# A change to a kernel

A Trainium2 kernel in raw Bass. Each change is traced through the code before it is run; then its result is given, and at the end why.

## The inputs

From the reference program:

~~~python
D_MODEL = 1024
BATCH = 1
SEQ = 512
DEPTH = 1
CHUNK = 64
HEAD_DIM = 64
SB_HEADS = 8
FOX_HEADS = 8
SB_WIDTH = SB_HEADS * HEAD_DIM
FOX_WIDTH = FOX_HEADS * HEAD_DIM
MIX_WIDTH = SB_WIDTH + FOX_WIDTH
FFN_HIDDEN = 2816
Q_BLOCK = 128
N_SUBLAYERS = 3
EPS = 1e-6
IN_COLS = 3 * SB_WIDTH + 4 * FOX_WIDTH + FOX_HEADS
kernel_name = 'hybrid_stickbreak_forgetting_macaron_block'
_drawn_inputs = setup_inputs
def setup_inputs(seed: int = 0) -> dict:
    key = jax.random.key(seed)
    ks = jax.random.split(key, 24)
    f32 = jnp.float32
    def nrm(k, shape, s):
        return jax.random.normal(k, shape, f32) * s
    def gain(k, shape):
        return 1.0 + 0.05 * jax.random.normal(k, shape, f32)
    d = D_MODEL
    return {
        'x': jax.random.normal(ks[0], (BATCH, SEQ, d), f32),
        'c': jax.random.normal(ks[1], (BATCH, d), f32),
        'w_ada': nrm(ks[2], (DEPTH, d, 3 * N_SUBLAYERS * d), 0.5 * d ** -0.5),
        'b_ada': nrm(ks[3], (DEPTH, 3 * N_SUBLAYERS * d), 0.02),
        'g_ffn1': gain(ks[4], (DEPTH, d)),
        'w_ffn1_up': nrm(ks[5], (DEPTH, d, 2 * FFN_HIDDEN), d ** -0.5),
        'w_ffn1_down': nrm(ks[6], (DEPTH, FFN_HIDDEN, d), FFN_HIDDEN ** -0.5),
        'g_mix': gain(ks[7], (DEPTH, d)),
        'w_in': nrm(ks[8], (DEPTH, d, IN_COLS), d ** -0.5),
        'b_forget': 2.0 + 0.5 * jax.random.normal(ks[9], (DEPTH, FOX_HEADS), f32),
        'g_fox_q': gain(ks[10], (DEPTH, HEAD_DIM)),
        'g_fox_k': gain(ks[11], (DEPTH, HEAD_DIM)),
        'g_sb_out': gain(ks[12], (DEPTH, SB_WIDTH)),
        'g_fox_out': gain(ks[13], (DEPTH, FOX_WIDTH)),
        'w_out': nrm(ks[14], (DEPTH, MIX_WIDTH, d), MIX_WIDTH ** -0.5),
        'g_ffn2': gain(ks[15], (DEPTH, d)),
        'w_ffn2_up': nrm(ks[16], (DEPTH, d, 2 * FFN_HIDDEN), d ** -0.5),
        'w_ffn2_down': nrm(ks[17], (DEPTH, FFN_HIDDEN, d), FFN_HIDDEN ** -0.5),
        'g_final': gain(ks[18], (d,)),
    }
def setup_inputs(seed=0):
    import zlib
    import numpy as np
    out = dict(_drawn_inputs(seed))
    spreads = {}
    factors = {'g_ffn1': 7.599,
     'g_mix': 3.992,
     'g_fox_q': 8.0,
     'g_fox_k': 8.0,
     'g_sb_out': 27.889,
     'g_fox_out': 42.478,
     'g_ffn2': 7.903}
    for name, (base, spread) in spreads.items():
        noise = np.random.default_rng([zlib.crc32(name.encode()), seed]).standard_normal(out[name].shape)
        drawn = base * np.exp(spread * noise) if base else spread * noise
        out[name] = __import__('jax').numpy.asarray(drawn.astype(out[name].dtype))
    for name, factor in factors.items():
        out[name] = (out[name] * factor).astype(out[name].dtype)
    return out
~~~

## The kernel

This version passes the check below. Parts that the changes do not touch are left out, as marked.

~~~python
from contextlib import ExitStack
import concourse.bass as bass
from concourse import mybir
ALU = mybir.AluOpType
ACT = mybir.ActivationFunctionType
F32 = mybir.dt.float32
F32R = mybir.dt.float32r
BF16 = mybir.dt.bfloat16
AX_X = mybir.AxisListType.X
EXP_LN_SET = "natural_log_exp_and_others"
P = 128
SEQ = 512
TB = SEQ // P
D = 1024
KC = D // P
FFN = 2816
FC = FFN // P
HD = 64
# ... lines 19 to 31 stand in the diff
N_MIX = 4 * 2 + 2 * JOBS + (JOBS - SBJ)
T_OUT = T_MIX + N_MIX
T_UP2 = T_OUT + KC
T_DOWN2 = T_UP2 + 2 * FC
N_TILES = T_DOWN2 + 2 * len(NAT_PARTS)
RAW = 4
SPLIT = 2
UNITS = (
# ... lines 40 to 47 left out
def chunks():
# ... lines 49 to 56 left out
    assert tile == T_MIX + N_MIX
# ... lines 58 to 63 stand in the diff
    array = {"proj": 12, "scores": 4, "values": 4, "turn": 2}
    spent, since = [0], {}
# ... lines 66 to 70 left out
    def move(force=False):
        if not chains or (chains[0][0][0] == "stat" and not force and spent[0] - since["chain"] < LAG):
            return
        stage = chains[0].pop(0)
# ... lines 75 to 81 left out
    def tick(force=False):
# ... lines 83 to 91 left out
    queue = [(c, part, half) for c, chunk in enumerate(CHUNKS)
             for part in range(2 if chunk[0] == "v" else 1) for half in range(2)]
    at_start = 8
    total = len(queue)
    def unread():
        return ([c for _, c in evacs]
                + [norms[chain[0][1]][2] for chain in chains
                   if norms[chain[0][1]][2] is not None and chain[0][0] != "part"])
# ... lines 100 to 105 stand in the diff
                return False
            while any(set(banks_of(c)) & set(banks_of(x)) for x in unread()):
                tick(True)
        queue.pop(0)
        emit("proj", tile + part, c, half)
        if half == 1:
            splits.append(("split", tile + part + SPLIT))
            if kind != "v" or part == 1:
                if kind in "qk" and n >= SBJ:
                    head_norm(kind, n, c)
                else:
                    evacs.append(("evac", c))
        return True
    def made_first(j):
        return ([("evac", c) for c, chunk in enumerate(CHUNKS) if chunk[0] in "qk" and chunk[1] == j < SBJ]
                + [("part", m) for m, norm in enumerate(norms) if norm[0] in "qk" and norm[1] == j])
# ... lines 122 to 127 stand in the diff
        split()
# ... lines 129 to 131 left out
    for p, (j, u) in enumerate(units):
        before = units[p - 1] if p else None
        due = min(total, at_start + PACE * (p + 1) // 10)
        while u == 0 and any(step in made_first(j) for step in evacs + [chain[-1] for chain in chains]):
            tick(True)
        emit("scores", j, u)
# ... lines 138 to 144 stand in the diff
        if u == 1 and j:
# ... lines 146 to 175 left out
):
    ctx = ExitStack()
    with ctx:
        def sem(name):
            return ctx.enter_context(nc.semaphore(name))
# ... lines 181 to 187 left out
        def at(name, shape, dt, offset):
            return nc.alloc_sbuf_tensor_at(name, shape, dt, offset=slab_base + offset)
        def keep(name, shape, dt=F32):
            t = at(name, shape, dt, top[0])
            top[0] += size(shape, dt)
            return t
        slab_base = nc.sbuf_base - 207 * 1024
        xT = keep("xT", [P, KC, SEQ])
        w_raw = keep("w_raw", [P, RAW, WS])
        w_hi = keep("w_hi", [P, SPLIT, WS], F32R)
        w_lo = keep("w_lo", [P, SPLIT, WS], F32R)
        ident = keep("ident", [P, P])
        ident_bf = keep("ident_bf", [P, P], BF16)
        mask_strict = keep("mask_strict", [P, P], BF16)
        mask_causal = keep("mask_causal", [P, P], BF16)
        pair_mean = keep("pair_mean", [P, P])
        ones = keep("ones", [P, 1])
# ... lines 205 to 211 stand in the diff
        cond = keep("cond", [P, KC])
# ... lines 213 to 215 left out
        tmp_a = keep("tmp_a", [P, 2, SEQ])
        tmp_b = keep("tmp_b", [P, 2, SEQ])
        ssum = keep("ssum", [P, SEQ])
        rstd = keep("rstd", [P, SEQ])
        h_offset = top[0]
        h_hi = keep("h_hi", [P, KC, SEQ], F32R)
        h_lo = keep("h_lo", [P, KC, SEQ], F32R)
        region = top[0]
        hid_hi = at("hid_hi", [P, FC, SEQ], F32R, region)
        hid_lo = at("hid_lo", [P, FC, SEQ], F32R, region + FC * SEQ * 4)
        ada_w = at("ada_w", [P, 2, KC, P], F32, region + 2 * FC * SEQ * 4)
# ... lines 227 to 232 stand in the diff
        diag = at("diag", [P, KC, P], F32, h_offset + (TB + 2) * D * 4)
# ... lines 234 to 248 left out
        wf_hi = at("wf_hi", [P, KC, P], F32R, beyond)
        wf_lo = at("wf_lo", [P, KC, P], F32R, beyond + 3 * SEQ * 4)
# ... lines 251 to 256 stand in the diff
        ada_in = [sem("ada_loaded0"), sem("ada_loaded1")]
        gfin_in = sem("gfin_in")
        consts = sem("consts")
        w_hi_done, w_lo_done, w_used = sem("w_hi_done"), sem("w_lo_done"), sem("w_used")
        vec_turned, vec_cols = sem("vec_turned"), sem("vec_cols")
        cond_ready = sem("cond_ready")
        x_turned = sem("x_turned")
# ... lines 264 to 271 stand in the diff
        wf_split, wf_split_hi, f_logit, f_act, f_dve = (
            sem("wf_split"), sem("wf_split_hi"), sem("f_logit"), sem("f_act"), sem("f_dve"))
        chunk_hi, qk_ready, v_ready = (
            sem("chunk_hi"), sem("qk_ready"), sem("v_ready"))
# ... lines 276 to 287 left out
        out_acc, gacc_done, diag_done, row_done, row_copied = (
            sem("out_acc"), sem("gacc_done"), sem("diag_done"), sem("row_done"), sem("row_copied"))
# ... lines 290 to 297 left out
        ada_v = w_ada.rearrange("o (k p) n -> (o p) k n", p=P)
        def col(row, n=1):
            return vcol[:, row:row + n]
        R_BADA, R_G = 0, (NADA, NADA + KC, NADA + 2 * KC)
        R_GO = NADA + 3 * KC
        R_C = R_GO + JOBS
        R_GQ, R_GK = R_C + KC, R_C + KC + 1
        def tile8(buf, slot, k=KC):
            return buf[:, slot, 0:WS].rearrange("p (k n) -> p k n", k=KC)[:, 0:k, :]
# ... lines 307 to 310 left out
        def turned(u):
# ... lines 312 to 314 left out
                return [(u // 3, slice(2, 9, 3), slice(0, 3)), (u // 3, slice(0, 1), slice(3, 4))]
# ... lines 316 to 321 stand in the diff
            what, n, _, _ = CHUNKS[ci]
# ... lines 323 to 344 left out
        def _(pool):
            g = nc.gpsimd
            made = [0]
            def link(ins):
                made[0] += 1
                ins.then_inc(consts, 1)
                pool.wait_ge(consts, made[0])
# ... lines 352 to 373 stand in the diff
                g.memset(part.bitcast(F32), 0.0).then_inc(mix_zero, 1)
                pool.wait_ge(mix_zero, n + 1)
        @block.sync
        def _(sp):
            def load_w(t, slot, dst, src, first=False):
                if not first:
                    sp.wait_ge(w_lo_done, t - RAW + 1)
                sp.dma_start(dst, src).then_inc(w_in_sem[slot], 16)
            def load_up(ffn, base, f, j, first=False):
# ... lines 383 to 392 stand in the diff
                                   (g_ffn2, R_G[2], KC), (g_sb_out, R_GO, SBJ), (g_fox_out, R_GO + SBJ, SBJ),
                                   (c, R_C, KC)):
                sp.dma_start(vecs[row:row + rows, :], src.rearrange("o (r p) -> (o r) p", p=P)).then_inc(vec_in, 16)
                n += 1
            for src, row in ((g_fox_q, R_GQ), (g_fox_k, R_GK)):
                for h in range(2):
# ... lines 399 to 417 stand in the diff
                for j in range(2):
                    load_up(0, T_UP1, 2 * i + j, j)
                    for s in range(2):
                        load_ada(ADA0 + 4 * i + 2 * j + s, s)
            with sp.Fori(0, 2) as i:
                for j in range(4):
                    for part, (k0, nk) in enumerate(DOWN_PARTS):
                        t = T_DOWN1 + 3 * j + part
# ... lines 426 to 458 left out
        def _(pe):
            mm = nc.tensor.matmul
            def three(dst, wh, wl, xh, xl, start, stop, skip=False):
                mm(dst, wh, xh, start=start, stop=False, skip_group_check=skip)
                mm(dst, wh, xl, start=False, stop=False, skip_group_check=skip)
# ... lines 464 to 511 stand in the diff
                        pe.wait_ge(hid_f32, hid0 + f - 1)
                    for k in range(KC):
                        last = three(bank[2 * half + j][:], tile8(w_hi, half)[:, k, :], tile8(w_lo, half)[:, k, :],
# ... lines 515 to 528 stand in the diff
                    n = 4 * i + j
                    pe.wait_ge(x_upd, n + KC - 1)
                    for part, (k0, nk) in enumerate(DOWN_PARTS):
                        t = T_DOWN1 + 3 * j + part
                        split_ready(12 * i + t)
                        for k in range(nk):
                            last = three(bank[j % 2][:], tile8(w_hi, t % 2)[:, k, :], tile8(w_lo, t % 2)[:, k, :],
                                         hid_hi[:, k0 + k, :], hid_lo[:, k0 + k, :],
                                         part == 0 and k == 0, k0 + k == FC - 1)
# ... lines 538 to 545 stand in the diff
                pe.wait_ge(h_done, KC + k + 1)
# ... lines 547 to 651 left out
            with pe.Fori(0, KC // 4) as i:
                for j in range(4):
                    n = 4 * i + j
                    pe.wait_ge(x_upd, n + 2 * KC - 1)
                    split_ready(n + T_OUT)
                    for k in range(KC):
                        last = three(bank[j % 2][:], tile8(w_hi, j % 2)[:, k, :], tile8(w_lo, j % 2)[:, k, :],
# ... lines 659 to 665 stand in the diff
                last = mm(bank[4 + k // 4][:, (k % 4) * P:(k % 4 + 1) * P], ones[:, 0:1].broadcast_to([P, P]),
# ... lines 667 to 692 left out
        def _(act):
            a = nc.scalar.activation
            def split_hi(t, slot=None, raw=None, gate_used=True):
                s = t % SPLIT if slot is None else slot
                r = t % RAW if raw is None else raw
                act.wait_ge(w_in_sem[r], turns(t, r))
                if gate_used:
                    act.wait_ge(*(tile_used(t - SPLIT) if isinstance(t, int) else (w_used, t - SPLIT + 1)))
                a(w_hi[:, s, :], w_raw[:, r, :], ACT.Copy).then_inc(w_hi_done, 1)
# ... lines 702 to 708 stand in the diff
            for k in range(KC):
                act.wait_ge(x_turned, k + 1)
# ... lines 711 to 744 stand in the diff
                    split_hi(t + SPLIT, half, (2 * j + half + SPLIT) % RAW)
# ... lines 746 to 758 stand in the diff
            ffn_up(T_UP1, 0, True)
            with act.Fori(0, 2) as i:
                for j in range(4):
                    for part in range(3):
                        t = T_DOWN1 + 3 * j + part
# ... lines 764 to 776 stand in the diff
            f_z, f_e = ssum[0:JOBS, :], nrm[0:JOBS, :]
            a(f_z, bank[5][0:JOBS, :], ACT.Identity, bias=b_f[:]).then_inc(f_act, 1)
# ... lines 779 to 896 left out
            with act.Fori(0, KC // 4) as i:
                for j in range(4):
# ... lines 899 to 905 stand in the diff
# ... lines 906 to 938 left out
        def _(dve):
            v = nc.vector
            def split_lo(t, slot=None, raw=None):
                s = t % SPLIT if slot is None else slot
                r = t % RAW if raw is None else raw
                dve.wait_ge(w_hi_done, t + 1)
                v.tensor_tensor(w_lo[:, s, :], w_raw[:, r, :], w_hi[:, s, :].bitcast(F32), ALU.subtract)\
                    .then_inc(w_lo_done, 1)
            def add_square(n, j):
# ... lines 948 to 1038 stand in the diff
                    for part in range(3):
# ... lines 1040 to 1044 left out
                    dve.wait_ge(w_used, 12 * i + T_DOWN1 + 3 * j + 3)
                    v.scalar_tensor_tensor(xT[:, bass.ds(n, 1), :], bank[j % 2][:].rearrange("p (o s) -> p o s", o=1),
# ... lines 1047 to 1055 stand in the diff
            f_z, f_e = ssum[0:JOBS, :], nrm[0:JOBS, :]
# ... lines 1057 to 1065 left out
            for step in STEPS:
# ... lines 1067 to 1174 left out
                elif kind == "unload":
# ... lines 1176 to 1178 left out
                    for h, dst, src in turned(u):
                        last = v.tensor_tensor(pt_lo[:, h, dst, :], blocks(bank[4 + unit % 2], src),
# ... lines 1181 to 1189 stand in the diff
                    split_lo(n + T_OUT + SPLIT, j % SPLIT, (j + SPLIT) % RAW)
                    dve.wait_ge(w_used, n + T_OUT + 1)
                    v.scalar_tensor_tensor(xT[:, bass.ds(n, 1), :], bank[j % 2][:].rearrange("p (o s) -> p o s", o=1),
# ... lines 1193 to 1201 stand in the diff
            v.tensor_scalar(gate[:], ada[:, g2:g2 + KC], 0.5, None, ALU.mult).then_inc(scaled, 1)
            dve.wait_ge(scaled, 1)
            dve.wait_ge(w_used, T_DOWN2)
# ... lines 1205 to 1255 left out
~~~

## The check

Each version is built for the chip and then run in the instruction-level simulator with its race detector on. The run must end, and the outputs must be finite and agree with the reference within bounds. A version can fail by a data race, a semaphore race, a deadlock, NaN or inf, wrong values, a read of memory that it has not written, or a refusal by the build. The simulator fills memory that was never written with NaN and refuses most reads of bytes that still belong to an earlier tile. The race detector takes semaphore waits and drains, with what follows from them, as order. Queue order serves between TensorE's matmuls and transposes, except in the row-tile case below; on another engine it does not order a compute instruction's write after an earlier compute instruction's read, whatever the distance. It also counts as data races, when nothing orders them, two engines on one PSUM bank and 32-partition quadrant, reads included; two matmuls from different row tiles of one tiling mode into one bank and quadrant; and two Pool instructions in which different Q7 cores both read or both write the same 16 partitions, the cores being counted from each operand's start partition. A wait on an engine's compute instruction covers its earlier compute instructions. Most reads of SBUF or PSUM bytes last written under another tensor's name are refused, padding included.

## Change 1, to the kernel above

~~~diff
--- before.py
+++ after.py
@@ -19,13 +19,15 @@
 JOBS = 8
 SBJ = 4
 EPS = 1e-6
-N_CONSTS = 17
+N_IDENT, N_CONSTS = 2, 15
 NEG = -(2.0 ** 126)
 WS = 1024
 DOWN_PARTS = ((0, 8), (8, 8), (16, 6))
 NAT_PARTS = ((0, 2), (2, 2), (4, 1), (5, 1)) + tuple((k, 2) for k in range(6, 22, 2))
 NADA = 9 * KC
 ADA0 = 2 * KC
+ADA_ROLE = "GDP" * 5 + "G"
+ADA_SUMS = [p for p in range(ADA0) if ADA_ROLE[p] != "P"]
 T_UP1 = 0
 T_DOWN1 = T_UP1 + 2 * FC
 T_MIX = T_DOWN1 + 3 * KC
@@ -58,6 +60,7 @@
     return out
 CHUNKS = chunks()
 PACE = 14
+BEHIND = 3
 LAG = 6
 def mixer_steps():
     steps, norms, chains, evacs, splits = [], [], [], [], []
@@ -100,6 +103,8 @@
     def proj(force=True):
         c, part, half = queue[0]
         kind, n, _, tile = CHUNKS[c]
+        if half == 0 and not force and spent[0] - since.get(("tile", tile + part), -LAG) < LAG:
+            return False
         if part == half == 0:
             if not force and (any(set(banks_of(c)) & set(banks_of(x)) for x in unread())
                               or any(spent[0] - since.get(b, -LAG) < LAG for b in banks_of(c))):
@@ -122,6 +127,7 @@
     def split():
         for step in splits:
             emit(*step)
+            since["tile", step[1]] = spent[0]
         splits.clear()
     for _ in range(at_start):
         proj()
@@ -138,7 +144,7 @@
         emit("prep", j, u)
         move()
         if total - len(queue) < due:
-            proj()
+            proj(total - len(queue) < due - BEHIND)
         decays = u == 4 and SBJ <= j + 1 < JOBS
         if decays:
             emit("decay", j + 1, 0)
@@ -205,7 +211,6 @@
         rowsel_f = keep("rowsel_f", [HD, JOBS])
         rowsel = keep("rowsel", [HD, JOBS], F32R)
         vcol = keep("vcol", [P, P])
-        ada_raw = keep("ada_raw", [P, NADA])
         ada = keep("ada", [P, NADA])
         amp = keep("amp", [P, KC])
         gate = keep("gate", [P, KC])
@@ -227,6 +232,10 @@
         ada_acc = at("ada_acc", [P, 2, P], F32, region + 2 * FC * SEQ * 4 + 2 * D * 4)
         x_nat = at("x_nat", [P, TB, D], F32, region)
         vecs = at("vecs", [P, P], F32, region + TB * D * 4)
+        ada_first = at("ada_first", [P, ADA0 - 4, KC, P], F32, region + TB * D * 4 + 512)
+        w2_hi = at("w2_hi", [P, SPLIT, WS], F32R, region + TB * D * 4 + 512 + (ADA0 - 4) * D * 4)
+        w2_lo = at("w2_lo", [P, SPLIT, WS], F32R, region + TB * D * 4 + 512 + (ADA0 - 2) * D * 4)
+        assert TB * D * 4 + 512 + ADA0 * D * 4 <= 2 * FC * SEQ * 4
         x2_nat = at("x2_nat", [P, TB, D], F32, h_offset)
         gate_row = at("gate_row", [P, D], F32, h_offset + TB * D * 4)
         gfin_row = at("gfin_row", [P, D], F32, h_offset + (TB + 1) * D * 4)
@@ -251,6 +260,11 @@
         wf_raw = at("wf_raw", [P, KC, JOBS], F32, beyond + 5 * SEQ * 4)
         assert top[0] <= 207 * 1024 and region + 2 * FC * SEQ * 4 + 2 * D * 4 + P * 8 <= 207 * 1024, top
         bank = [ctx.enter_context(nc.psum_tensor(f"bank{i}", [P, SEQ], F32)) for i in range(8)]
+        wf_zero = sem("wf_zero")
+        ada_first_in = [sem(f"ada_first_in{p}") for p in range(ADA0)]
+        amp_done = sem("amp_done")
+        sq_summed, rowsel_done = sem("sq_summed"), sem("rowsel_done")
+        ada_prod_dve, ada_prod_pool = sem("ada_prod_dve"), sem("ada_prod_pool")
         vec_zero, vec_in, fbias_in, wf_in = sem("vec_zero"), sem("vec_in"), sem("fbias_in"), sem("wf_in")
         x_in = [sem("x_in0"), sem("x_in1")]
         w_in_sem = [sem(f"w_loaded{i}") for i in range(RAW)]
@@ -264,8 +278,7 @@
         x_upd, sq_done, sq_added = sem("x_upd"), sem("sq_done"), sem("sq_added")
         sum_done, ln_done, rstd_done = sem("sum_done"), sem("ln_done"), sem("rstd_done")
         xn_done, h_full, h_hi_done, h_done = sem("xn_done"), sem("h_full"), sem("h_hi_done"), sem("h_done")
-        ada_prod, ada_red, ada_col, ada_out, coef, coef_dve = (
-            sem("ada_prod"), sem("ada_red"), sem("ada_col"), sem("ada_out"), sem("coef"), sem("coef_dve"))
+        ada_red, ada_col, ada_out, coef = sem("ada_red"), sem("ada_col"), sem("ada_out"), sem("coef")
         silu_done, hid_f32, hid_hi_done, hid_done = (
             sem("silu_done"), sem("hid_f32"), sem("hid_hi_done"), sem("hid_done"))
         mix_zero = sem("mix_zero")
@@ -316,6 +329,13 @@
             return [(0, slice(1, 5, 3), slice(0, 2)), (1, slice(1, 5, 3), slice(2, 4))]
         def blocks(b, which):
             return b[:].rearrange("p (b n) -> p b n", n=P)[:, which, :]
+        def stage(p):
+            return ada_first[:, p - 2, :, :] if 2 <= p < ADA0 - 2 else ada_w[:, p % 2, :, :]
+        def prods(role, p):
+            return ADA_ROLE[:p + 1].count(role)
+        def by_cond(engine, tile):
+            return engine.tensor_tensor(tile, tile, cond[:].rearrange("p (k o) -> p k o", o=1)
+                                        .broadcast_to([P, KC, P]), ALU.mult)
         def norm_of(what, j):
             return [n for n, e in enumerate(NORMS) if e[0:2] == (what, j)][0]
         def chunk_read(ci):
@@ -352,22 +372,39 @@
             def select(buf, compare, fill, base, width):
                 link(g.affine_select(out=buf[:], in_=buf[:], compare_op=compare, fill=fill, base=base,
                                      pattern=[[-1, width]], channel_multiplier=1))
-            g.memset(vecs[:], 0.0).then_inc(vec_zero, 1)
-            pool.wait_ge(vec_zero, 1)
-            for buf in (ident, ident_bf, mask_strict, mask_causal, pair_mean, rowsel_f):
+            link(g.memset(ident[:], 0.0))
+            select(ident, ALU.not_equal, 1.0, 0, P)
+            for buf in (ident_bf, mask_strict, mask_causal, pair_mean, rowsel_f):
                 link(g.memset(buf[:], 0.0))
             link(g.memset(ones[:], 1.0))
-            for buf in (ident, ident_bf):
-                select(buf, ALU.not_equal, 1.0, 0, P)
+            select(ident_bf, ALU.not_equal, 1.0, 0, P)
             select(mask_strict, ALU.is_gt, NEG, 0, P)
             select(mask_causal, ALU.is_ge, NEG, 0, P)
             for h in range(2):
                 link(g.memset(pair_mean[h * HD:(h + 1) * HD, h * HD:(h + 1) * HD], 1.0 / HD))
             for base in (0, -32):
                 select(rowsel_f, ALU.not_equal, 1.0, base, JOBS)
-            for buf in (wf_hi, wf_lo):
-                link(g.memset(buf[:].bitcast(F32), 0.0))
             assert made[0] == N_CONSTS
+            pool.wait_ge(cond_ready, 1)
+            for p in range(ADA0):
+                if ADA_ROLE[p] == "G":
+                    pool.wait_ge(ada_first_in[p], 16)
+                    by_cond(g, stage(p)).then_inc(ada_prod_pool, 1)
+                    pool.wait_ge(ada_prod_pool, prods("G", p))
+                if p in (4, 6, 10, 12):
+                    t = (4, 6, 10, 12).index(p)
+                    pool.wait_ge(w_hi_done, t + 1)
+                    hi, lo = (w_hi, w_lo) if t < SPLIT else (w2_hi, w2_lo)
+                    g.tensor_tensor(lo[:, t % SPLIT, :], w_raw[:, t, :], hi[:, t % SPLIT, :].bitcast(F32),
+                                    ALU.subtract).then_inc(w_lo_done, 1)
+                    pool.wait_ge(w_lo_done, t + 1)
+            def ada_tile(n, slot):
+                pool.wait_ge(ada_in[slot], 8 * n + 16 - 8 * slot - 8 * ADA0)
+                by_cond(g, ada_w[:, slot, :, :]).then_inc(ada_prod_pool, 1)
+                pool.wait_ge(ada_prod_pool, n + 1 - ADA0 + ADA_ROLE.count("G"))
+            with pool.Fori(0, (NADA - ADA0) // 2) as i:
+                for slot in range(2):
+                    ada_tile(2 * i + ADA0 + slot, slot)
             pool.wait_ge(w_used, T_MIX)
             for n, part in enumerate((v_hi[:, :, :, 1, :], v_lo[:, :, :, 1, :], pt_hi[:, :, ZERO_BLOCK, :],
                                       pt_lo[:, :, ZERO_BLOCK, :], f_cum[:])):
@@ -383,10 +420,19 @@
                 for half in range(2):
                     load_w(base + 2 * f + half, 2 * j + half, tile8(w_raw, 2 * j + half),
                            up_v[ffn][:, :, bass.ds(f * P + half * FFN, P)], first)
-            def load_ada(a, slot, first=False):
-                if not first:
-                    sp.wait_ge(ada_red, a - 1)
+            def load_ada(a, slot):
+                sp.wait_ge(ada_red, a - ADA0 + len(ADA_SUMS) - 1)
                 sp.dma_start(ada_w[:, slot, :, :], ada_v[:, :, bass.ds(a * P, P)]).then_inc(ada_in[slot], 16)
+            def load_ada_first(p):
+                if p >= ADA0 - 2:
+                    sp.wait_ge(ada_red, p - ADA0 + 3)
+                a = p // 2 + KC * (p % 2)
+                sp.dma_start(stage(p), ada_v[:, :, a * P:(a + 1) * P]).then_inc(ada_first_in[p], 16)
+            def load_x(half):
+                sp.dma_start(x_nat[:, :, half * 512:(half + 1) * 512],
+                             x.rearrange("o (t p) d -> (o p) t d", p=P)[:, :, half * 512:(half + 1) * 512])\
+                  .then_inc(x_in[half], 16)
+            load_x(0)
             sp.wait_ge(vec_zero, 1)
             n = 0
             for src, row, rows in ((b_ada, R_BADA, NADA), (g_ffn1, R_G[0], KC), (g_mix, R_G[1], KC),
@@ -399,19 +445,14 @@
                     sp.dma_start(vecs[row:row + 1, h * HD:(h + 1) * HD], src).then_inc(vec_in, 16)
                     n += 1
             assert n == 11
+            load_x(1)
+            for p in range(ADA0):
+                load_ada_first(p)
+                if p in (3, 7):
+                    load_up(0, T_UP1, p // 4, p // 4, True)
             sp.dma_start(b_f[:], b_forget.rearrange("o h -> h o")).then_inc(fbias_in, 16)
             sp.dma_start(wf_raw[:], in_v[:, :, 7 * 512:7 * 512 + JOBS]).then_inc(wf_in, 16)
-            for half in range(2):
-                sp.dma_start(x_nat[:, :, half * 512:(half + 1) * 512],
-                             x.rearrange("o (t p) d -> (o p) t d", p=P)[:, :, half * 512:(half + 1) * 512])\
-                  .then_inc(x_in[half], 16)
-            for a in range(2):
-                load_ada(a, a, True)
-            for j in range(2):
-                load_up(0, T_UP1, j, j, True)
-            with sp.Fori(1, ADA0 // 2) as i:
-                for s in range(2):
-                    load_ada(2 * i + s, s)
+            sp.wait_ge(ada_col, ADA0 - 1)
             for s in range(4):
                 load_ada(ADA0 + s, s % 2)
             with sp.Fori(1, FC // 2) as i:
@@ -464,48 +505,62 @@
                 return mm(dst, wl, xh, start=False, stop=stop, skip_group_check=skip)
             def split_ready(t):
                 pe.wait_ge(w_lo_done, t + 1)
+            pe.wait_ge(consts, N_IDENT)
+            pe.wait_ge(vec_in, 16 * 11)
+            nc.tensor.transpose(bank[7][:, 0:P], vecs[:], ident[:]).then_inc(vec_turned, 1)
             pe.wait_ge(consts, N_CONSTS)
-            pe.wait_ge(vec_in, 16 * 11)
-            nc.tensor.transpose(bank[6][:, 0:P], vecs[:], ident[:]).then_inc(vec_turned, 1)
+            for k in range(KC + 1):
+                if k < KC:
+                    if k % 4 == 0:
+                        pe.wait_ge(x_in[k // 4], 16)
+                    if k >= 2:
+                        pe.wait_ge(x_upd, k - 1)
+                    for t in range(TB):
+                        last = nc.tensor.transpose(bank[k % 2][:, t * P:(t + 1) * P],
+                                                   x_nat[:, t, k * P:(k + 1) * P], ident[:])
+                    last.then_inc(x_turned, 1)
+                if k:
+                    pe.wait_ge(sq_done, k)
+                    mm(bank[6][:], ones[:, 0:1].broadcast_to([P, P]), tmp_a[:, (k - 1) % 2, :], start=k == 1,
+                       stop=k == KC).then_inc(sq_summed, 1)
+            def sum_squares(s):
+                pe.wait_ge(sq_added, (KC + 1) * s)
+                mm(bank[6][:], ones[:, 0:1].broadcast_to([P, P]), ssum[:], start=True, stop=True).then_inc(sum_done, 1)
+            def ada_column_first(p):
+                b = bank[4 + (p // 2) % 2][:, p % 2:p % 2 + 1]
+                if p >= 4 and p % 2 == 0:
+                    pe.wait_ge(ada_out, p - 2)
+                if ADA_ROLE[p] == "P":
+                    pe.wait_ge(ada_first_in[p], 16)
+                    for k in range(KC):
+                        last = mm(b, stage(p)[:, k, :], cond[:, k:k + 1], start=k == 0, stop=k == KC - 1)
+                else:
+                    n = ADA_SUMS.index(p)
+                    pe.wait_ge(ada_red, n + 1)
+                    last = mm(b, ada_acc[:, n % 2, :], ones[:], start=True, stop=True)
+                last.then_inc(ada_col, 1)
+            def ada_column(a, slot, bank_read=True):
+                pe.wait_ge(ada_red, a + len(ADA_SUMS) - ADA0 + 1)
+                if bank_read:
+                    pe.wait_ge(ada_out, a - 1)
+                mm(bank[4 + slot][:, 0:1], ada_acc[:, (slot + len(ADA_SUMS)) % 2, :], ones[:], start=True, stop=True)\
+                    .then_inc(ada_col, 1)
+            pe.wait_ge(cond_ready, 1)
+            for p in range(8):
+                ada_column_first(p)
+            split_ready(3)
             for k in range(KC):
-                if k % 4 == 0:
-                    pe.wait_ge(x_in[k // 4], 16)
-                if k >= 2:
-                    pe.wait_ge(x_upd, k - 1)
-                for t in range(TB):
-                    last = nc.tensor.transpose(bank[k % 2][:, t * P:(t + 1) * P], x_nat[:, t, k * P:(k + 1) * P],
-                                               ident[:])
-                last.then_inc(x_turned, 1)
-            def sum_squares(s):
-                pe.wait_ge(sq_added, KC * (s + 1))
-                if s == 0:
-                    pe.wait_ge(vec_cols, 1)
-                mm(bank[6][:], ones[:, 0:1].broadcast_to([P, P]), ssum[:], start=True, stop=True).then_inc(sum_done, 1)
-            def ada_column(a, slot, first=False):
-                pe.wait_ge(ada_red, a + 1)
-                if not first:
-                    pe.wait_ge(ada_out, a - 1)
-                mm(bank[4 + slot][:, 0:1], ada_acc[:, slot, :], ones[:], start=True, stop=True).then_inc(ada_col, 1)
-            sum_squares(0)
-            for a in range(2):
-                ada_column(a, a, True)
-            with pe.Fori(1, ADA0 // 2) as i:
-                for s in range(2):
-                    ada_column(2 * i + s, s)
-            def up_pair(base, f, j, hid0, h0, with_ada, first):
-                if first and j == 0:
-                    split_ready(base + 1)
-                    for k in range(KC):
-                        pe.wait_ge(h_done, h0 + k + 1)
-                        for half in range(2):
-                            last = three(bank[2 * half][:], tile8(w_hi, half)[:, k, :], tile8(w_lo, half)[:, k, :],
-                                         h_hi[:, k, :], h_lo[:, k, :], k == 0, k == KC - 1)
-                            if k == KC - 1:
-                                last.then_inc(w_used, 1)
-                    if with_ada:
-                        for s in range(2):
-                            ada_column(ADA0 + s, s)
-                    return
+                if k >= 1 and 2 * k + 7 < ADA0:
+                    ada_column_first(2 * k + 6)
+                    ada_column_first(2 * k + 7)
+                pe.wait_ge(h_done, k + 1)
+                for n in range(4):
+                    hi, lo = (w_hi, w_lo) if n < SPLIT else (w2_hi, w2_lo)
+                    last = three(bank[2 * (n % 2) + n // 2][:], tile8(hi, n % 2)[:, k, :], tile8(lo, n % 2)[:, k, :],
+                                 h_hi[:, k, :], h_lo[:, k, :], k == 0, k == KC - 1)
+                    if k == KC - 1:
+                        last.then_inc(w_used, 1)
+            def up_pair(base, f, j, hid0, with_ada, first=False):
                 for half in range(2):
                     split_ready(base + 2 * f + half)
                     if half == 0 and not first:
@@ -515,14 +570,12 @@
                                      h_hi[:, k, :], h_lo[:, k, :], k == 0, k == KC - 1)
                     last.then_inc(w_used, 1)
                     if with_ada:
-                        ada_column(ADA0 + 2 * f + half, half)
-            def ffn_up(base, hid0, h0, with_ada):
+                        ada_column(ADA0 + 2 * f + half - 1, 1 - half)
+            for s in range(3):
+                ada_column(ADA0 + s, s % 2)
+            with pe.Fori(1, FC // 2) as i:
                 for j in range(2):
-                    up_pair(base, j, j, hid0, h0, with_ada, True)
-                with pe.Fori(1, FC // 2) as i:
-                    for j in range(2):
-                        up_pair(base, 2 * i + j, j, hid0, h0, with_ada, False)
-            ffn_up(T_UP1, 0, 0, True)
+                    up_pair(T_UP1, 2 * i + j, j, 0, True)
             pe.wait_ge(hid_done, FC)
             with pe.Fori(0, 2) as i:
                 for j in range(4):
@@ -538,8 +591,9 @@
                         last.then_inc(w_used, 1)
                         if (3 * j + part) % 2 == 0:
                             a = (3 * j + part) // 2
-                            ada_column(6 * i + ADA0 + 2 * FC + a, a % 2)
+                            ada_column(6 * i + ADA0 + 2 * FC + a - 1, (a - 1) % 2)
             sum_squares(1)
+            ada_column(NADA - 1, 1)
             pe.wait_ge(wf_split, 1)
             pe.wait_ge(ada_out, NADA)
             for k in range(KC):
@@ -659,7 +713,18 @@
                                      o_hi[:, k, :], o_lo[:, k, :], k == 0, k == KC - 1)
                     last.then_inc(w_used, 1)
             sum_squares(2)
-            ffn_up(T_UP2, FC, 2 * KC, False)
+            split_ready(T_UP2 + 1)
+            for k in range(KC):
+                pe.wait_ge(h_done, 2 * KC + k + 1)
+                for half in range(2):
+                    last = three(bank[2 * half][:], tile8(w_hi, half)[:, k, :], tile8(w_lo, half)[:, k, :],
+                                 h_hi[:, k, :], h_lo[:, k, :], k == 0, k == KC - 1)
+                    if k == KC - 1:
+                        last.then_inc(w_used, 1)
+            up_pair(T_UP2, 1, 1, FC, False, True)
+            with pe.Fori(1, FC // 2) as i:
+                for j in range(2):
+                    up_pair(T_UP2, 2 * i + j, j, FC, False)
             pe.wait_ge(hid_done, 2 * FC)
             pe.wait_ge(diag_done, KC)
             for k in range(KC):
@@ -702,7 +767,7 @@
             def turns(t, r):
                 return 4 * t + 16 - 4 * r
             act.wait_ge(vec_turned, 1)
-            a(vcol[:], bank[6][:, 0:P], ACT.Copy).then_inc(vec_cols, 1)
+            a(vcol[:], bank[7][:, 0:P], ACT.Copy).then_inc(vec_cols, 1)
             act.wait_ge(vec_cols, 1)
             a(cond[:], col(R_C, KC), ACT.Silu).then_inc(cond_ready, 1)
             nc.scalar.preload_act_table_set(EXP_LN_SET)
@@ -711,34 +776,55 @@
                 a(xT[:, k, :], bank[k % 2][:], ACT.Copy).then_inc(x_upd, 1)
                 act.wait_ge(x_upd, k + 1)
                 if k >= 2:
-                    act.wait_ge(sq_added, k - 1)
+                    act.wait_ge(sq_summed, k - 1)
                 a(tmp_a[:, k % 2, :], xT[:, k, :], ACT.Square).then_inc(sq_done, 1)
             def make_rstd(s):
-                act.wait_ge(sum_done, s + 1)
+                if s:
+                    act.wait_ge(sum_done, s)
+                else:
+                    act.wait_ge(sq_summed, KC)
                 a(rstd[:], bank[6][:], ACT.Ln, bias=EPS, scale=1.0 / D).then_inc(ln_done, 1)
                 act.wait_ge(ln_done, s + 1)
                 a(rstd[:], rstd[:], ACT.Exp, scale=-0.5).then_inc(rstd_done, 1)
+            def make_h_chunk(s, k):
+                n = KC * s + k
+                act.wait_ge(xn_done, n + 1)
+                if k >= 2:
+                    act.wait_ge(h_done, n - 1)
+                a(tmp_b[:, k % 2, :], tmp_a[:, k % 2, :], ACT.Identity, scale=amp[:, k:k + 1],
+                  bias=ada[:, 3 * KC * s + k:3 * KC * s + k + 1]).then_inc(h_full, 1)
+                act.wait_ge(h_full, n + 1)
+                a(h_hi[:, k, :], tmp_b[:, k % 2, :], ACT.Copy).then_inc(h_hi_done, 1)
             def make_h(s):
-                act.wait_ge(coef, s + 1)
+                act.wait_ge(coef, s)
                 for k in range(KC):
-                    n = KC * s + k
-                    act.wait_ge(xn_done, n + 1)
-                    if k >= 2:
-                        act.wait_ge(h_done, n - 1)
-                    a(tmp_b[:, k % 2, :], tmp_a[:, k % 2, :], ACT.Identity, scale=amp[:, k:k + 1],
-                      bias=ada[:, 3 * KC * s + k:3 * KC * s + k + 1]).then_inc(h_full, 1)
-                    act.wait_ge(h_full, n + 1)
-                    a(h_hi[:, k, :], tmp_b[:, k % 2, :], ACT.Copy).then_inc(h_hi_done, 1)
-            def ada_copy(n, slot):
+                    make_h_chunk(s, k)
+            def ada_bias(n, slot):
                 act.wait_ge(ada_col, n + 1)
-                a(ada_raw[:, bass.ds(n, 1)], bank[4 + slot][:, 0:1], ACT.Copy).then_inc(ada_out, 1)
+                a(ada[:, bass.ds(n, 1)], bank[4 + slot][:, 0:1], ACT.Identity,
+                  bias=vcol[:, bass.ds(n, 1)]).then_inc(ada_out, 1)
+            def ada_bias_first(k):
+                act.wait_ge(ada_col, 2 * k + 2)
+                for half in range(2):
+                    n = KC * half + k
+                    a(ada[:, n:n + 1], bank[4 + k % 2][:, half:half + 1], ACT.Identity,
+                      bias=col(R_BADA + n)).then_inc(ada_out, 1)
+                act.wait_ge(ada_out, 2 * k + 2)
+                a(amp[:, k:k + 1], ada[:, KC + k:KC + k + 1], ACT.Identity, scale=col(R_G[0] + k),
+                  bias=col(R_G[0] + k)).then_inc(amp_done, 1)
+                act.wait_ge(amp_done, k + 1)
+            def split_first(t):
+                act.wait_ge(w_in_sem[t], 16)
+                hi = w_hi if t < SPLIT else w2_hi
+                a(hi[:, t % SPLIT, :], w_raw[:, t, :], ACT.Copy).then_inc(w_hi_done, 1)
             make_rstd(0)
-            for t in range(2):
-                split_hi(t, gate_used=False)
-            with act.Fori(0, ADA0 // 2) as i:
-                for s in range(2):
-                    ada_copy(2 * i + s, s)
-            make_h(0)
+            split_first(0)
+            split_first(1)
+            for k in range(KC):
+                ada_bias_first(k)
+                make_h_chunk(0, k)
+                if k in (0, 1):
+                    split_first(k + 2)
             def up_chunk(base, f, j, hid0, with_ada):
                 for half in range(2):
                     t = base + 2 * f + half
@@ -746,13 +832,26 @@
                     if half == 0:
                         a(tmp_a[:, j, :], bank[j][:], ACT.Silu).then_inc(silu_done, 1)
                     if with_ada:
-                        ada_copy(ADA0 + 2 * f + half, half)
+                        ada_bias(ADA0 + 2 * f + half - 1, 1 - half)
+                hidden_high(f, j, hid0)
+            def hidden_high(f, j, hid0):
                 act.wait_ge(hid_f32, hid0 + f + 1)
                 a(hid_hi[:, bass.ds(f, 1), :], tmp_b[:, j:j + 1, :], ACT.Copy).then_inc(hid_hi_done, 1)
             def ffn_up(base, hid0, with_ada):
                 nc.scalar.preload_act_table_set("silu_and_others")
-                for j in range(2):
-                    up_chunk(base, j, j, hid0, with_ada)
+                if with_ada:
+                    for j in range(2):
+                        split_hi(base + 2 * SPLIT + j)
+                        if j == 1:
+                            act.wait_ge(w_used, base + 3)
+                        a(tmp_a[:, j, :], bank[j][:], ACT.Silu).then_inc(silu_done, 1)
+                    for j in range(2):
+                        hidden_high(j, j, 0)
+                    for s in range(3):
+                        ada_bias(ADA0 + s, s % 2)
+                else:
+                    for j in range(2):
+                        up_chunk(base, j, j, hid0, with_ada)
                 with act.Fori(1, FC // 2) as i:
                     for j in range(2):
                         up_chunk(base, 2 * i + j, j, hid0, with_ada)
@@ -764,13 +863,14 @@
                         split_hi(12 * i + t + SPLIT, (t + SPLIT) % SPLIT, (t + SPLIT) % RAW)
                         if (3 * j + part) % 2 == 0:
                             m = (3 * j + part) // 2
-                            ada_copy(6 * i + ADA0 + 2 * FC + m, m % 2)
+                            ada_bias(6 * i + ADA0 + 2 * FC + m - 1, (m - 1) % 2)
                     n = 4 * i + j
                     act.wait_ge(x_upd, n + KC + 1)
-                    act.wait_ge(sq_added, n + KC - 1)
+                    act.wait_ge(sq_added, n + 1)
                     a(tmp_a[:, j % 2:j % 2 + 1, :], xT[:, bass.ds(n, 1), :], ACT.Square).then_inc(sq_done, 1)
             nc.scalar.preload_act_table_set(EXP_LN_SET)
             make_rstd(1)
+            ada_bias(NADA - 1, 1)
             make_h(1)
             act.wait_ge(f_logit, 1)
             act.wait_ge(fbias_in, 16)
@@ -899,7 +999,7 @@
                     split_hi(4 * i + j + T_OUT + SPLIT, j % SPLIT, (j + SPLIT) % RAW)
                     n = 4 * i + j
                     act.wait_ge(x_upd, n + 2 * KC + 1)
-                    act.wait_ge(sq_added, n + 2 * KC - 1)
+                    act.wait_ge(sq_added, n + KC + 2)
                     a(tmp_a[:, j % 2:j % 2 + 1, :], xT[:, bass.ds(n, 1), :], ACT.Square).then_inc(sq_done, 1)
             make_rstd(2)
             make_h(2)
@@ -948,91 +1048,108 @@
                 dve.wait_ge(sq_done, n + 1)
                 dve.wait_ge(sq_added, n)
                 v.tensor_tensor(ssum[:], ssum[:], tmp_a[:, j % 2, :], ALU.add).then_inc(sq_added, 1)
+            v.memset(vecs[:], 0.0).then_inc(vec_zero, 1)
+            for buf in (wf_hi, wf_lo):
+                v.memset(buf[:].bitcast(F32), 0.0).then_inc(wf_zero, 1)
             dve.wait_ge(consts, N_CONSTS)
-            v.tensor_copy(rowsel[:], rowsel_f[:]).then_inc(coef_dve, 1)
-            dve.wait_ge(sq_done, 1)
-            v.tensor_copy(ssum[:], tmp_a[:, 0, :]).then_inc(sq_added, 1)
-            for k in range(1, KC):
-                add_square(k, k)
-            def ada_tile(n, slot, first=False):
-                dve.wait_ge(ada_in[slot], 8 * n + 16 - 8 * slot)
-                v.tensor_tensor(ada_w[:, slot, :, :], ada_w[:, slot, :, :],
-                                cond[:].rearrange("p (k o) -> p k o", o=1).broadcast_to([P, KC, P]), ALU.mult)\
-                    .then_inc(ada_prod, 1)
-                dve.wait_ge(ada_prod, n + 1)
-                if not first:
-                    dve.wait_ge(ada_col, n - 1)
-                v.tensor_reduce(ada_acc[:, slot, :], ada_w[:, slot, :, :].rearrange("p k n -> p n k"), AX_X, ALU.add)\
+            v.tensor_copy(rowsel[:], rowsel_f[:]).then_inc(rowsel_done, 1)
+            def reduce_tile(n, tile):
+                return v.tensor_reduce(ada_acc[:, n % 2, :], tile.rearrange("p k n -> p n k"), AX_X, ALU.add)\
                     .then_inc(ada_red, 1)
-            dve.wait_ge(cond_ready, 1)
-            for n in range(2):
-                ada_tile(n, n, True)
-            for t in range(2):
-                split_lo(t)
-            with dve.Fori(1, ADA0 // 2) as i:
-                for s in range(2):
-                    ada_tile(2 * i + s, s)
-            def coefficients(s, lo, hi):
+            def ada_first_tile(p):
+                if ADA_ROLE[p] == "P":
+                    return
+                if ADA_ROLE[p] == "D":
+                    dve.wait_ge(ada_first_in[p], 16)
+                    by_cond(v, stage(p)).then_inc(ada_prod_dve, 1)
+                    dve.wait_ge(ada_prod_dve, prods("D", p))
+                else:
+                    dve.wait_ge(ada_prod_pool, prods("G", p))
+                n = ADA_SUMS.index(p)
+                if n >= 2:
+                    dve.wait_ge(ada_col, ADA_SUMS[n - 2] + 1)
+                reduce_tile(n, stage(p))
+            def ada_tile(n, slot):
+                dve.wait_ge(ada_prod_pool, n + 1 - ADA0 + ADA_ROLE.count("G"))
+                dve.wait_ge(ada_col, n - 1)
+                reduce_tile(slot + len(ADA_SUMS), ada_w[:, slot, :, :])
+            def coefficients(s, hi):
                 dve.wait_ge(ada_out, hi)
-                v.tensor_tensor(ada[:, lo:hi], ada_raw[:, lo:hi], col(R_BADA + lo, hi - lo), ALU.add)\
-                    .then_inc(coef_dve, 1)
-                dve.wait_ge(coef_dve, 2 + s)
-                if s:
-                    dve.wait_ge(h_full, KC * s)
+                dve.wait_ge(h_full, KC * s)
                 v.scalar_tensor_tensor(amp[:], ada[:, (3 * s + 1) * KC:(3 * s + 2) * KC], 1.0, col(R_G[s], KC),
                                        ALU.add, ALU.mult).then_inc(coef, 1)
+            def x_normed(s, k):
+                n = KC * s + k
+                if k >= 2:
+                    dve.wait_ge(h_full, n - 1)
+                v.tensor_tensor(tmp_a[:, k % 2, :], xT[:, k, :], rstd[:], ALU.mult).then_inc(xn_done, 1)
             def normed(s):
                 dve.wait_ge(rstd_done, s + 1)
                 for k in range(KC):
-                    n = KC * s + k
-                    if k >= 2:
-                        dve.wait_ge(h_full, n - 1)
-                    v.tensor_tensor(tmp_a[:, k % 2, :], xT[:, k, :], rstd[:], ALU.mult).then_inc(xn_done, 1)
+                    x_normed(s, k)
                     if k:
-                        h_low(n - 1)
+                        h_low(KC * s + k - 1)
                 h_low(KC * s + KC - 1)
             def h_low(n):
                 k = n % KC
                 dve.wait_ge(h_hi_done, n + 1)
                 v.tensor_tensor(h_lo[:, k, :], tmp_b[:, k % 2, :], h_hi[:, k, :].bitcast(F32), ALU.subtract)\
                     .then_inc(h_done, 1)
-            coefficients(0, 0, ADA0)
-            normed(0)
-            for half in range(2):
-                ada_tile(ADA0 + half, half)
-            def up_chunk(base, f, j, hid0, with_ada, first, ada_done=False):
-                for half in range(2):
-                    if with_ada and not ada_done:
-                        ada_tile(ADA0 + 2 * f + half, half)
-                    split_lo(base + 2 * f + half + SPLIT, half, (2 * j + half + SPLIT) % RAW)
+            dve.wait_ge(cond_ready, 1)
+            for p in range(8):
+                ada_first_tile(p)
+            dve.wait_ge(rstd_done, 1)
+            for k in range(KC):
+                x_normed(0, k)
+                if 2 * k + 9 < ADA0:
+                    ada_first_tile(2 * k + 8)
+                    ada_first_tile(2 * k + 9)
+                h_low(k)
+            def hidden(base, f, j, hid0, first):
                 dve.wait_ge(silu_done, hid0 + f + 1)
                 dve.wait_ge(w_used, base + 2 * f + 2)
                 if not first:
                     dve.wait_ge(hid_done, hid0 + f - 1)
                 v.tensor_tensor(tmp_b[:, j, :], tmp_a[:, j, :], bank[2 + j][:], ALU.mult).then_inc(hid_f32, 1)
+            def hidden_low(f, j, hid0):
                 dve.wait_ge(hid_hi_done, hid0 + f + 1)
                 v.tensor_tensor(hid_lo[:, bass.ds(f, 1), :], tmp_b[:, j:j + 1, :],
                                 hid_hi[:, bass.ds(f, 1), :].bitcast(F32), ALU.subtract).then_inc(hid_done, 1)
+            def up_chunk(base, f, j, hid0, with_ada, first):
+                for half in range(2):
+                    if with_ada:
+                        ada_tile(ADA0 + 2 * f + half, half)
+                    split_lo(base + 2 * f + half + SPLIT, half, (2 * j + half + SPLIT) % RAW)
+                hidden(base, f, j, hid0, first)
+                hidden_low(f, j, hid0)
             def ffn_up(base, hid0, with_ada):
-                for j in range(2):
-                    up_chunk(base, j, j, hid0, with_ada, True, j == 0)
+                if with_ada:
+                    for j in range(2):
+                        split_lo(base + 2 * SPLIT + j)
+                    for j in range(2):
+                        hidden(base, j, j, hid0, True)
+                    for j in range(2):
+                        hidden_low(j, j, hid0)
+                    for s in range(4):
+                        ada_tile(ADA0 + s, s % 2)
+                else:
+                    for j in range(2):
+                        up_chunk(base, j, j, hid0, with_ada, True)
                 with dve.Fori(1, FC // 2) as i:
                     for j in range(2):
                         up_chunk(base, 2 * i + j, j, hid0, with_ada, False)
             ffn_up(T_UP1, 0, True)
             dve.wait_ge(wf_in, 16)
+            dve.wait_ge(wf_zero, 2)
             v.tensor_copy(wf_hi[:, :, 0:JOBS], wf_raw[:]).then_inc(wf_split_hi, 1)
             dve.wait_ge(wf_split_hi, 1)
             v.tensor_tensor(wf_lo[:, :, 0:JOBS], wf_raw[:], wf_hi[:, :, 0:JOBS].bitcast(F32), ALU.subtract)\
                 .then_inc(wf_split, 1)
             g0 = 2 * KC
             dve.wait_ge(ada_out, g0 + KC)
-            v.tensor_tensor(ada[:, g0:g0 + KC], ada_raw[:, g0:g0 + KC], col(R_BADA + g0, KC), ALU.add)\
-                .then_inc(gacc_done, 1)
+            v.tensor_scalar(gate[:], ada[:, g0:g0 + KC], 0.5, None, ALU.mult).then_inc(gacc_done, 1)
+            v.memset(ssum[:], 0.0).then_inc(sq_added, 1)
             dve.wait_ge(gacc_done, 1)
-            v.tensor_scalar(gate[:], ada[:, g0:g0 + KC], 0.5, None, ALU.mult).then_inc(gacc_done, 1)
-            v.memset(ssum[:], 0.0).then_inc(gacc_done, 1)
-            dve.wait_ge(gacc_done, 3)
             with dve.Fori(0, 2) as i:
                 for j in range(4):
                     n = 4 * i + j
@@ -1047,9 +1164,9 @@
                                            gate[:, bass.ds(n, 1)], xT[:, bass.ds(n, 1), :], ALU.mult, ALU.add)\
                         .then_inc(x_upd, 1)
                     dve.wait_ge(sq_done, n + KC + 1)
-                    dve.wait_ge(sq_added, n + KC)
+                    dve.wait_ge(sq_added, n + 1)
                     v.tensor_tensor(ssum[:], ssum[:], tmp_a[:, j % 2, :], ALU.add).then_inc(sq_added, 1)
-            coefficients(1, 3 * KC, 6 * KC)
+            coefficients(1, 6 * KC)
             normed(1)
             dve.wait_ge(mix_zero, 5)
             dve.wait_ge(f_act, 4)
@@ -1181,9 +1298,9 @@
                                                pt_hi[:, h, dst, :].bitcast(F32), ALU.subtract)
                     last.then_inc(pt_ready, 1)
             g1 = 5 * KC
-            v.memset(ssum[:], 0.0).then_inc(gacc_done, 1)
+            v.memset(ssum[:], 0.0).then_inc(sq_added, 1)
             v.tensor_copy(gate[:], ada[:, g1:g1 + KC]).then_inc(gacc_done, 1)
-            dve.wait_ge(gacc_done, 5)
+            dve.wait_ge(gacc_done, 2)
             with dve.Fori(0, KC // 4) as i:
                 for j in range(4):
                     n = 4 * i + j
@@ -1193,9 +1310,9 @@
                                            gate[:, bass.ds(n, 1)], xT[:, bass.ds(n, 1), :], ALU.mult, ALU.add)\
                         .then_inc(x_upd, 1)
                     dve.wait_ge(sq_done, n + 2 * KC + 1)
-                    dve.wait_ge(sq_added, n + 2 * KC)
+                    dve.wait_ge(sq_added, n + KC + 2)
                     v.tensor_tensor(ssum[:], ssum[:], tmp_a[:, j % 2, :], ALU.add).then_inc(sq_added, 1)
-            coefficients(2, 6 * KC, 9 * KC)
+            coefficients(2, 9 * KC)
             normed(2)
             ffn_up(T_UP2, FC, False)
             g2 = 8 * KC
~~~

### Trace

1. The diff, hunk by hunk.
- Constants: `N_IDENT, N_CONSTS = 2, 15`, `ADA_ROLE`, `ADA_SUMS`.
- Mixer schedule: `BEHIND`, the `since["tile", ...]` marks, `proj(force)`.
- SBUF: `ada_raw` goes; `ada_first`, `w2_hi`, `w2_lo` are placed in `region`, beside `x_nat` and `vecs`.
- Semaphores: `wf_zero`, `ada_first_in`, `amp_done`, `sq_summed`, `rowsel_done`, `ada_prod_dve`/`ada_prod_pool` come; `ada_prod`, `coef_dve` go.
- Pool: reordered constants, "G" products, low parts of weight tiles 0 to 3, all later ada products.
- SP: `load_ada` has a new wait, `load_ada_first`, `load_x`, new order of loads.
- PE: vecs transpose into bank 7, sums of squares in bank 6, ada columns in banks 4 and 5, first four weight tiles together in banks 0 to 3, ada columns one step late.
- ACT: `ada_bias`, `ada_bias_first`, `split_first`, new prologue of `ffn_up`.
- DVE: `vecs` and `wf` zeroing, first ada tiles, new prologue of `ffn_up`, `sq_added` and `gacc_done` recounted.

2. Constants. Ident memset and select give 2; five memsets 7; ones 8; the `ident_bf` select 9; two masks 11; `pair_mean` twice 13; `rowsel_f` twice 15. This equals `N_CONSTS`, so the assert holds. `ADA_ROLE` has 16 letters: G at 0,3,6,9,12,15, D at 1,4,7,10,13, P at 2,5,8,11,14. `ADA_SUMS` is 0,1,3,4,6,7,9,10,12,13,15, length 11.

3. Layout. `vecs` ends at region+16896. `ada_first` takes 12×4096 up to 66048, `w2_hi` up to 74240, `w2_lo` up to 82432, against 2·22·512·4 = 90112. The new assert holds. `top` only shrinks.

4. Can `hid_lo` overwrite `w2_hi` while PE still reads it? Chunk f of `hid_lo` is at 45056+2048f, so only f ≥ 10 meets 66048. That write needs `w_used` of at least 22, long past the fourth tile. For f=0 the bytes belong to `ada_first` of p=8 and 9, whose sums PE waited for before its k=7 matmuls. `dve.wait_ge(w_used, base + 2 * f + 2)` closes it.

5. Sums of squares. ACT rewrites `tmp_a[:, k % 2]` after `sq_summed >= k-1`; for k=2 that is the matmul reading chunk 0. `make_rstd(0)` waits for 8. Second round: the memset makes `sq_added` 1, eight adds make 9 = (KC+1)·1. Third round: 10, then 18. The waits n+1 and n+KC+2 name the preceding add. `gacc_done` gives 1, then 2, on the printed lines.

6. First ada columns. Even p≥4 waits `ada_out >= p-2`: p=4 needs 2, given by `ada_bias_first(0)`, which read bank 4. Chunk k sits in bank 4+k%2, columns 0 and 1, with a = k and KC+k. That matches `n = KC * half + k`. `amp = scale*g + g` is the former (1+scale)·g.

7. Does this first phase cycle? DVE tiles 0 to 7 need at most `ada_col >= 5`; column 4 needs `ada_out >= 2`, which ACT gives after `split_first(1)`. PE column 6 needs `ada_out >= 4`, after ACT's chunk 0, which needs `xn_done >= 1`; DVE gives it after tile 7. Pool's low part for t=3 needs `w_hi_done >= 4`, after ACT's chunk 1, which needs `xn_done >= 2`. DVE reaches that after tile 9, needing `ada_col >= 7`, which is column 6. Middle trip: DVE tile 13 needs `ada_col >= 11`; column 10 needs `ada_out >= 8` from `ada_bias_first(3)`, after chunk 2 with `xn_done >= 3`, already given. Last: tile 15 needs `ada_col >= 13`; column 12 needs `ada_out >= 10`, after chunk 3 with `xn_done >= 4`, also given. The phase completes with `ada_red` = 11, `ada_col` = 16, `w_hi_done` = 4, `w_lo_done` = 4, `w_used` = 4.

8. Banks of the first four tiles: n=0→0, 1→2, 2→1, 3→3. ACT's silu uses `bank[j]`, DVE `bank[2 + j]`, so f=0 takes 0 and 2, f=1 takes 1 and 3. They agree.

9. SP after the first ada loads. `sp.wait_ge(ada_col, ADA0 - 1)` passes. Then `for s in range(4): load_ada(ADA0 + s, s % 2)`, each with `sp.wait_ge(ada_red, a - ADA0 + len(ADA_SUMS) - 1)`:
- a=16: 10, passes.
- a=17: 11, passes.
- a=18: 12.
- a=19: 13.
Who makes the twelfth `ada_red`? Only `reduce_tile` increments it; the first eleven are the members of `ADA_SUMS`. The twelfth is DVE's `ada_tile(ADA0 + 0, 0)`.

10. Where does DVE issue that tile? After the k loop it enters `ffn_up(T_UP1, 0, True)`, whose first lines are `for j in range(2): split_lo(base + 2 * SPLIT + j)`, that is tiles 4 and 5. Then come `hidden` and `hidden_low`, and only then `for s in range(4): ada_tile(ADA0 + s, s % 2)`. `split_lo(4)` does `dve.wait_ge(w_hi_done, t + 1)` = 5.

11. Who makes `w_hi_done` 5? `split_first` gave 4. The fifth is ACT's `split_hi(base + 2 * SPLIT + j)`, t=4, r=0, with `act.wait_ge(w_in_sem[r], turns(t, r))` = 4·4+16−0 = 32. `w_in_sem[0]` stands at 16 from tile 0. The second load into slot 0 is tile 4.

12. Who loads tile 4? The two early `load_up` calls, at p=3 and p=7, cover f=0 and f=1, tiles 0 to 3. Tile 4 is f=2, the first `load_up(0, T_UP1, 2 * i + j, j)` in `sp.Fori(1, FC // 2)`. It stands after `load_ada(18)` and `load_ada(19)` on the same sequencer. Its own wait, `w_lo_done >= 1`, is met but never reached.

13. The ring is therefore: SP at `ada_red >= 12` → DVE `ada_tile(16)`, behind `split_lo(4)` → `w_hi_done >= 5` → ACT `split_hi(4)` → `w_in_sem[0] >= 32` → SP's load of tile 4, behind `load_ada(18)`. Could another engine supply a link? Pool makes products and the low parts of tiles 0 to 3, and neither it nor PE increments any of these three semaphores. Before the change DVE reduced tiles 16 and 17 ahead of `ffn_up`, so SP could go on. Nothing breaks the ring now.

14. Remaining places. The lagged columns are consistent: three before the loop, f=2 half 0 gives a=19 in slot 1, the down loop ends at 70, then 71. `ada_acc` parity is (slot+11)%2 on both engines. `coef` is awaited as 1 and 2 and made twice. Pool's subtraction and products have SBUF operands only, legal for GpSimd.

15. Weighing. Up to `w_used` = 4 the waits traced close without a race or unwritten read. Then SP, ACT and DVE stop in the three-way wait of step 13. It depends on no timing, so it occurs on every schedule, before any output is written. The forecast is a deadlock at the start of the first FFN's second weight round.

Verdict before the run: it deadlocks (chance of passing: 3 in 100).

### Result

The version deadlocked.

~~~text
DeadlockException: Deadlock detected!
simulate(): machine quiescent with 8 timeline(s) still parked — deadlock:
  Core 0: ACT waits for SP, SP waits for DVE, DVE waits for ACT.
  The program has branches, so an instruction said to be still to come may never run.
  Core 0: ACT is stuck at I-4259 (EventSemaphore, just before kernel.py:766): w_loaded0 (Sem128) is 16 and must be >= 32. SP I-286 (DMACopy, kernel.py:418) would add 16, but comes 6 instructions after I-267, where SP is stuck; 15 more instructions would add to it.
  Core 0: SP is stuck at I-267 (DMACopy, kernel.py:425): ada_red (Sem153) is 11 and must be >= 12. DVE I-5880 (TensorReduce, kernel.py:1057) would add 1, but comes 9 instructions after I-5865, where DVE is stuck; 13 more instructions would add to it.
  Core 0: DVE is stuck at I-5865 (TensorTensor, kernel.py:1045): w_hi_done (Sem136) is 4 and must be >= 5. ACT I-4260 (Activation, kernel.py:766) would add 1, but comes 1 instruction after I-4259, where ACT is stuck; 79 more instructions would add to it.
  Core 0: PE is stuck at I-1044 (EventSemaphore, just before kernel.py:546): ada_red (Sem153) is 11 and must be >= 12. DVE I-5880 (TensorReduce, kernel.py:1057) would add 1, but comes 9 instructions after I-5865, where DVE is stuck; 13 more instructions would add to it.
  Core 0: PL is stuck at I-193 (TensorTensor, kernel.py:337): ada_loaded0 (Sem132) is 16 and must be >= 32. SP I-267 (DMACopy, kernel.py:425) would add 16, but SP is stuck at it; 5 more instructions would 
~~~

## Trying a fix

Step 13 has the ring: `ada_red` 11 of 12 (SP and PE), `w_hi_done` 4 of 5 (DVE), `w_loaded0` 16 of 32 (ACT). DVE must reduce ada tiles 16 and 17 before `split_lo(4)`, releasing both `load_ada` calls ahead of tile 4's load.

~~~diff
--- before.py
+++ after.py
@@ -1125,4 +1125,6 @@
             def ffn_up(base, hid0, with_ada):
                 if with_ada:
+                    for s in range(2):
+                        ada_tile(ADA0 + s, s)
                     for j in range(2):
                         split_lo(base + 2 * SPLIT + j)
@@ -1131,5 +1133,5 @@
                     for j in range(2):
                         hidden_low(j, j, hid0)
-                    for s in range(4):
+                    for s in range(2, 4):
                         ada_tile(ADA0 + s, s % 2)
                 else:
~~~

Tiles 16 and 17 need `ada_col` 15 and 16 and `ada_prod_pool` 7 and 8, none of which needs tile 4. `ada_red` reaches 13, so SP passes both loads and then loads tiles 4 and 5. Tiles 18 and 19 stay after `hidden_low`; `load_ada(20)` needs 14 and follows tile 5. Reduction order and parity are unchanged. The main risk is a later fault, in the down loop or the mixer schedule, that the deadlock hid. Chance of passing: 82 in 100.

The patched version passed the check.

The pass confirms that the ring is gone and that no second fault stood behind it on these inputs; the patched version was not run on a chip. It cures the fault. It gives up part of the new prologue: two reductions again precede the low parts of tiles 4 and 5. "DVE must reduce" is too strong: SP could instead load tiles 4 and 5 ahead of `load_ada(18)`.

## Why change 1 failed

The rule is from the code: SP issues its loads in order, and a wait holds back every later one. Before the change, DVE reduced two ada tiles ahead of `ffn_up`, so that both gated loads could go before any later weight tile was needed.

The waits are semaphore waits in each engine's own stream, so a chip would hang too. The debugging page of the Trainium skill names an unsatisfiable set of waits as a cause of hangs.

The trace in hindsight. Right, and by the reported cause. Steps 9 to 13 decided it.

Step 4 has one false phrase: "p=8 and 9, whose sums PE waited for". `ADA_ROLE[8]` is P, so tile 8 has no sum in `ADA_SUMS`; PE reads it directly in eight matmuls. Only tile 9 is reduced. The closing wait on `w_used` still covers both.

The failing run bears out step 7: ACT, DVE and PE are each parked at a wait that stands after that engine's first-phase loop. That run did not reach the later rounds of steps 5 and 14. The patched version carries those lines unchanged and passed.

To carry over. When a change moves a consumer's work behind another wait, or puts loads ahead of others on one issuing queue, list that queue's loads in order and check that no load waits for work that itself needs a later load of the same queue.
